# A change to a kernel

A Trainium2 kernel in raw Bass for eight cores. Each change is traced through the code before it is run; then its result is given, and at the end why.

## The inputs

From the reference program:

~~~python
D_MODEL = 1024
BATCH = 1
SEQ = 512
DEPTH = 2
ATT_HEADS = 8
ATT_KV_HEADS = 2
HEAD_DIM = 64
WINDOW = 128
ROT_DIM = HEAD_DIM // 4
ROPE_THETA = 500000.0
SGU_GROUPS = 8
SGU_GROUP_DIM = 64
CHUNK = 128
CONV_WIDTH = 3
CONV_DIM = D_MODEL
D_FF = 2816
PLE_DIM = 256
N_EVEN = (DEPTH + 1) // 2
N_ODD = DEPTH // 2
ALPHA = (2 * DEPTH) ** 0.25
BETA = (8 * DEPTH) ** -0.25
LN_EPS = 1e-5
Q_W = ATT_HEADS * HEAD_DIM
KV_W = ATT_KV_HEADS * HEAD_DIM
SGU_W = SGU_GROUPS * SGU_GROUP_DIM
AB_IN = Q_W + 2 * KV_W + 2 * SGU_W
AB_OUT = Q_W + SGU_W
kernel_name = "hybrid_gmlp_swa_shortconv_deepnorm"
_drawn_inputs = setup_inputs
def setup_inputs(seed: int = 0) -> dict:
    key = jax.random.key(seed)
    ks = jax.random.split(key, 24)
    nrm = jax.random.normal
    f32 = jnp.float32
    x = nrm(ks[0], (BATCH, SEQ, D_MODEL), f32)
    p = nrm(ks[1], (DEPTH, BATCH, SEQ, PLE_DIM), f32)
    offset = jax.random.randint(ks[2], (BATCH, 1), 0, 4096, dtype=jnp.int32)
    positions = offset + jnp.arange(SEQ, dtype=jnp.int32)[None, :]
    ln_g = 1.0 + 0.02 * nrm(ks[3], (DEPTH, 3, D_MODEL), f32)
    ln_b = 0.02 * nrm(ks[4], (DEPTH, 3, D_MODEL), f32)
    ffn_w_gate = nrm(ks[5], (DEPTH, 2, D_MODEL, D_FF), f32) * D_MODEL ** -0.5
    ffn_w_up = nrm(ks[6], (DEPTH, 2, D_MODEL, D_FF), f32) * D_MODEL ** -0.5
    ffn_w_down = nrm(ks[7], (DEPTH, 2, D_FF, D_MODEL), f32) * (D_FF ** -0.5 * BETA)
    ab_w_in = nrm(ks[8], (N_EVEN, D_MODEL, AB_IN), f32) * D_MODEL ** -0.5
    ab_sinks = nrm(ks[9], (N_EVEN, ATT_HEADS), f32)
    sgu_ln_g = 1.0 + 0.02 * nrm(ks[10], (N_EVEN, SGU_W), f32)
    sgu_ln_b = 0.02 * nrm(ks[11], (N_EVEN, SGU_W), f32)
    sgu_w_s = nrm(ks[12], (N_EVEN, SGU_GROUPS, CHUNK, CHUNK), f32) * CHUNK ** -0.5
    sgu_b_s = 1.0 + 0.1 * nrm(ks[13], (N_EVEN, SGU_GROUPS, CHUNK), f32)
    ab_w_out = nrm(ks[14], (N_EVEN, AB_OUT, D_MODEL), f32) * (AB_OUT ** -0.5 * BETA)
    sc_w_in = nrm(ks[15], (N_ODD, D_MODEL, 3 * CONV_DIM), f32) * D_MODEL ** -0.5
    sc_conv_w = nrm(ks[16], (N_ODD, CONV_WIDTH, CONV_DIM), f32) * CONV_WIDTH ** -0.5
    sc_w_out = nrm(ks[17], (N_ODD, CONV_DIM, D_MODEL), f32) * (CONV_DIM ** -0.5 * BETA)
    ple_w_proj = nrm(ks[18], (DEPTH, PLE_DIM, D_MODEL), f32) * PLE_DIM ** -0.5
    ple_w_gate = nrm(ks[19], (DEPTH, D_MODEL, D_MODEL), f32) * D_MODEL ** -0.5
    return {"x": x, "p": p, "positions": positions, "ln_g": ln_g, "ln_b": ln_b,
            "ffn_w_gate": ffn_w_gate, "ffn_w_up": ffn_w_up, "ffn_w_down": ffn_w_down,
            "ab_w_in": ab_w_in, "ab_sinks": ab_sinks, "sgu_ln_g": sgu_ln_g, "sgu_ln_b": sgu_ln_b,
            "sgu_w_s": sgu_w_s, "sgu_b_s": sgu_b_s, "ab_w_out": ab_w_out,
            "sc_w_in": sc_w_in, "sc_conv_w": sc_conv_w, "sc_w_out": sc_w_out,
            "ple_w_proj": ple_w_proj, "ple_w_gate": ple_w_gate}
def setup_inputs(seed=0):
    import zlib
    import numpy as np
    out = dict(_drawn_inputs(seed))
    spreads = {}
    factors = {'ab_sinks': 8.0, 'sgu_ln_g': 8.0, 'sgu_ln_b': 8.0, 'sgu_b_s': 3.789}
    for name, (base, spread) in spreads.items():
        noise = np.random.default_rng([zlib.crc32(name.encode()), seed]).standard_normal(out[name].shape)
        drawn = base * np.exp(spread * noise) if base else spread * noise
        out[name] = __import__('jax').numpy.asarray(drawn.astype(out[name].dtype))
    for name, factor in factors.items():
        out[name] = (out[name] * factor).astype(out[name].dtype)
    return out
~~~

## The kernel

This version passes the check below. Parts that the changes do not touch are left out, as marked.

~~~python
from contextlib import ExitStack
import concourse.bass as bass
import numpy as np
from concourse import mybir
F32 = mybir.dt.float32
F32R = mybir.dt.float32r
I32 = mybir.dt.int32
ALU = mybir.AluOpType
ACT = mybir.ActivationFunctionType
AX = mybir.AxisListType
P = 128
CORES = 8
SEQ = 512
OWN = SEQ // CORES
HALO = 2
MAIN = OWN + HALO
EARLY = 128
WIN = EARLY + MAIN
D = 1024
DT = D // P
HALF = 512
QUADS = 2
QUARTER = 256
PER = DT // QUADS
DEPTH = 2
D_FF = 2816
FT = D_FF // P
FJOBS = FT // 2
# ... lines 29 to 48 left out
    for layer in range(DEPTH):
# ... lines 50 to 59 left out
        for name, count in (("ple_proj", 1), ("ple_gate", 4)):
# ... lines 61 to 64 left out
    slot, after, load = [], [], []
# ... lines 66 to 83 left out
    return c1, c2, float(TWO_PI - c1 - c2)
def build_program(nc, weights, xT, pT, positions, ln_gb, sinks, sgu_gb, sgu_wT, sgu_b, conv_w,
                  consts, att_mask, sgu_mask, starts, outT):
# ... lines 87 to 93 stand in the diff
        return (PARTS[n] - 1) % RING
    ctx = ExitStack()
    with ctx:
        def sb(name, shape, dt=F32):
            return ctx.enter_context(nc.sbuf_tensor(name, shape, dt))
        def sem(name):
            return ctx.enter_context(nc.semaphore(name))
        w_hi = sb("w_hi", [P, RING, SLAB], F32R)
        w_lo, raw = [], []
# ... lines 103 to 123 left out
        pack_hi, pack_lo = o_pack[:, :, 0:OWN], o_pack[:, :, OWN:2 * OWN]
# ... lines 125 to 130 left out
        normed = {"E": nc.alloc_sbuf_tensor_at("normed_E", [P, D], F32, offset=normed_at), "M": sb("normed_M", [P, D])}
        low_rows = nc.alloc_sbuf_tensor_at("low_rows", [P, QUADS, HALF], F32R, offset=normed_at)
# ... lines 133 to 140 left out
        ident_r = sb("ident_r", [P, P], F32R)
# ... lines 142 to 167 left out
        sv = {g: normed["E"][:, i * HALF:(i + 1) * HALF] for i, g in enumerate("EM")}
        su, mixed = (normed["M"][:, i * HALF:(i + 1) * HALF] for i in range(2))
        conv_c = probs[:, :, :, :].rearrange("p g j t -> p (g j t)")[:, 0:D]
# ... lines 171 to 177 stand in the diff
        hi_ready, lo_ready, slab_used = sem("hi_ready"), sem("lo_ready"), sem("slab_used")
        x_loaded = sem("x_loaded")
        head_hi, head_lo = sem("head_hi"), sem("head_lo")
# ... lines 181 to 188 left out
        xT_ready = {g: [sem(f"xT_ready_{g}{h}") for h in range(QUADS)] for g in "EM"}
        x_hi_ready = {g: [sem(f"x_hi_ready_{g}{h}") for h in range(QUADS)] for g in "EM"}
        x_lo_ready = {g: [sem(f"x_lo_ready_{g}{h}") for h in range(QUADS)] for g in "EM"}
        gate_done, wide_copied, wide_summed = sem("gate_done"), sem("wide_copied"), sem("wide_summed")
        wide_silu, wide_ready, wide_hi, wide_lo = (sem(n) for n in ("wide_silu", "wide_ready", "wide_hi", "wide_lo"))
        silu_ready, inner_ready, inner_turned = sem("silu_ready"), sem("inner_ready"), sem("inner_turned")
        inner_hi, inner_lo = sem("inner_hi"), sem("inner_lo")
        tile_done, tile_copied, tile_whole, tile_turned = (sem(n) for n in ("tile_done", "tile_copied", "tile_whole",
# ... lines 197 to 203 stand in the diff
        normed_ready = {g: [sem(f"normed_ready_{g}{h}") for h in range(QUADS)] for g in "EM"}
        x_turned = {g: sem(f"x_turned_{g}") for g in "EM"}
        for by_group in (xT_ready, x_hi_ready, x_lo_ready, var_ready, std_ready, shift_ready, normed_ready, x_turned):
            by_group["O"] = by_group["M"]
# ... lines 208 to 219 left out
        b_ready, b_turned, conv_ready, conv_hi, conv_lo = (sem(n) for n in ("b_ready", "b_turned", "conv_ready",
# ... lines 221 to 224 left out
        TOK = {"E": EARLY, "M": MAIN, "O": OWN}
        AT = {"E": 0, "M": EARLY, "O": EARLY + HALO}
        WIDE_BANKS = ((0, 1), (2, 3))
        UP_BANK, TURN_BANK = (0, 1), 7
        PACKED_UP_BANK = (0, 1, 2)
        FIRST_DOWN_BANKS, DOWN_BANKS = {"E": (4, 5), "M": (6, 7)}, {"M": (1, 3), "O": (3, 5)}
        FIRST_X_BANKS, X_BANKS = {"E": (0, 0, 1), "M": (2, 1, 3)}, {"M": (7, 6, 2), "O": (7, 7, 2)}
        ADDED_BANKS = (7, 2)
        OUT_BANKS = ((3, 5), (3, 4))
        PLE_BANKS, GATE_BANKS = ((4, 5), (4, 1)), (0, 6)
        PLE_GROUP = ("M", "O")
        Q_BANK, SU_BANK, KV_BANKS, SV_BANKS = 6, 7, {"E": 4, "M": 2}, {"E": 5, "M": 3}
        KT_BANK, QT_BANK, SCORE_BANK = 1, 0, (0, 2, 4, 6)
        PT_BANKS, PV_BANK, MIX_BANK, SGUT_BANK = {"E": (0, 2), "M": (4, 6)}, 0, 1, 2
# ... lines 239 to 243 left out
        PACKED, PACKED_FFN = ((1, 1), (1, 2)), (1, 1)
# ... lines 245 to 247 left out
        def groups_of(layer, half):
            return "EM" if (layer, half) == (0, 0) else "M"
        def x_banks(layer, half):
# ... lines 251 to 258 stand in the diff
            return buf[:, k, AT[g]:AT[g] + TOK[g]]
        def quad(buf, h, g):
            return buf[:, h * PER:(h + 1) * PER, AT[g]:AT[g] + TOK[g]]
        def high_cols(g):
            return slice(AT[g], AT[g] + TOK[g]) if g != "O" else slice(0, OWN)
# ... lines 264 to 271 left out
        def tiles(b, n, width, at=0):
            return bank[b][:, at:at + n * width].rearrange("p (k t) -> p k t", k=n)
        def x_tile(banks, d, n):
# ... lines 275 to 281 stand in the diff
                return pack_hi[:, k, :], pack_lo[:, k, :], src[:, :, HALO:MAIN]
            return o_hi[:, k, :], o_lo[:, k, :], src
        block = ctx.enter_context(nc.Block())
        @block.sync
        def _(sp):
            sp.dma_start(x[:, :, :], xT).then_inc(x_loaded, 16)
            for n in range(2):
                sp.dma_start(raw[SLOT[n]][:, :], weights[n]).then_inc(loaded[SLOT[n]], 16)
            for n in range(2, N_SLABS):
                if n >= RAW:
                    sp.wait_ge(slab_used, SLOT_AFTER[n])
                sp.dma_start(raw[SLOT[n]][:, :], weights[n]).then_inc(loaded[SLOT[n]], 16)
                if n == CONST_AT:
                    for dst, src in ((cst[:, :], consts), (pos[:, :], positions), (p_raw[:, :], pT), (gb[:, :, :, :], ln_gb),
                                     (nsink[:, :], sinks.broadcast_to([P, HEADS])), (sbias[0:MAIN, :], sgu_b),
                                     (taps[:, :, :], conv_w), (started[0:MAIN, :], starts)):
                        sp.dma_start(dst, src).then_inc(const_loaded, 16)
                if n == CONST_AT + 2:
                    for dst, src in ((spatial["E"][:, :, :], sgu_wT[0:EARLY]), (spatial["M"][0:MAIN, :, :], sgu_wT[EARLY:WIN]),
# ... lines 301 to 303 left out
                        sp.dma_start(dst, src).then_inc(mixer_loaded, 16)
            for h in range(QUADS):
                sp.wait_ge(xT_ready["M"][h], HALF_STEPS[h] * X_OF["ple", 1])
                sp.dma_start(outT[:, h * PER:(h + 1) * PER, :],
                             x[:, h * PER:(h + 1) * PER, EARLY + HALO:WIN]).then_inc(out_stored, 16)
            sp.wait_ge(out_stored, 16 * QUADS)
# ... lines 310 to 325 left out
            nc.gpsimd.tensor_tensor(sv["E"][:, :], sv["E"][:, :], sgu_gain[:, 0:HALF], ALU.mult).then_inc(v_chain, 1)
            pool.wait_ge(v_chain, 1)
            nc.gpsimd.tensor_tensor(sv["E"][:, :], sv["E"][:, :], sgu_gain[:, HALF:2 * HALF], ALU.add).then_inc(v_normed_E, 1)
        @block.scalar
        def _(act):
            done, warmed = [0], [0]
            def split_to(last):
                for n in range(done[0], min(last + 1, N_SLABS)):
                    done[0] = n + 1
                    if n in DIRECT:
                        continue
                    act.wait_ge(loaded[SLOT[n]], 16 * SLOT_LOAD[n])
                    if PARTS[n] > RING:
                        act.wait_ge(slab_used, SPLIT[PARTS[n] - 1 - RING] + 1)
                    nc.scalar.activation(w_hi[:, ring(n), :], raw[SLOT[n]][:, :], ACT.Copy).then_inc(hi_ready, 1)
# ... lines 341 to 402 left out
            def ffn(layer, half):
                n0, count = FIRST["up", layer, half], FJOBS * (2 * layer + half - 1)
                def inner_high(j):
                    act.wait_ge(inner_turned, count + j + 1)
                    dst, _, src = inner_places(layer, half, j)
                    nc.scalar.activation(dst, src, ACT.Copy).then_inc(inner_hi, 1)
                for j in range(FJOBS):
                    last = n0 + 2 * j + 1
                    split_to(last + 2)
                    act.wait_ge(slab_used, last + 1)
                    if j >= 2:
                        act.wait_ge(inner_ready, count + j - 1)
# ... lines 415 to 422 left out
            def packed_ffn(layer, half):
                n0, count = FIRST["up", layer, half], FJOBS * (2 * layer + half - 1)
                def copy_low(j):
                    act.wait_ge(slab_used, n0 + 2 * j + 2)
                    nc.scalar.activation(low_rows[:, 0, :], bank[PACKED_UP_BANK[j % 3]][:, :], ACT.Copy).then_inc(up_copied, 1)
                def silu(j):
                    act.wait_ge(up_whole, j + 1)
                    if j >= 2:
                        act.wait_ge(inner_ready, count + j - 1)
                    nc.scalar.activation(gate[0:OWN, j % 2, :], bank[PACKED_UP_BANK[j % 3]][0:OWN, 0:256],
                                         ACT.Silu).then_inc(silu_ready, 1)
# ... lines 434 to 440 stand in the diff
                    split_to(n0 + 2 * j + 3)
                    if j > 0:
# ... lines 443 to 450 left out
            def deviation(g, i):
                act.wait_ge(var_ready[g], i + 1)
                nc.scalar.activation(dev[g][0:TOK[g], 0:1], stats2[g][0:TOK[g], 1:2], ACT.Sqrt,
                                     bias=eps[0:TOK[g], 1:2]).then_inc(std_ready[g], 1)
            def normalise(g, i, h, banks):
                n = TOK[g]
                act.wait_ge(shift_ready[g], i + 1)
                nc.scalar.activation(normed[g][0:n, h * HALF:(h + 1) * HALF], sums(g, banks, h), ACT.Identity,
                                     scale=dev[g][0:n, 1:2], bias=shift[g][0:n, :]).then_inc(normed_ready[g][h], 1)
            def refresh(g, i, h, r, banks):
                act.wait_ge(x_turned[g], h + 1 if g == "E" else 3 * i + 3)
# ... lines 462 to 467 left out
                nc.scalar.activation(x_high(slice(h * PER, (h + 1) * PER), g), quad(x, h, g), ACT.Copy).then_inc(x_hi_ready[g][h], 1)
            def norm(layer, which, last, banks, next_func):
                i, r = 3 * layer + which, X_OF[layer, which]
# ... lines 471 to 484 stand in the diff
                    warm(next_func)
                if (layer, which) == (0, 0):
                    split_to(last + 3)
                    deviation("E", i)
                    act.wait_ge(spatial_ready, 2)
                    for h in range(QUADS):
                        normalise("E", i, h, banks)
                    split_to(last + 4)
                    for h in range(QUADS):
                        refresh("E", i, h, r, x_banks(layer, which))
            def attention_mixer():
                kv, sv_first, su_rest, out = (FIRST[n, 0] for n in ("kv", "sv", "su_rest", "mix_out"))
                act.wait_ge(setup_ready, 5)
                for i, g in enumerate("ME"):
                    split_to(sv_first + i)
                    act.wait_ge(*((main_kv_done, 1) if g == "M" else (slab_used, kv + 1)))
                    for head in range(KV):
                        c = slice(head * HEAD_DIM, (head + 1) * HEAD_DIM)
                        nc.scalar.activation(vz[g][0:TOK[g], head, c], bank[KV_BANKS[g]][0:TOK[g], P + c.start:P + c.stop],
                                             ACT.Copy).then_inc(vz_ready, 1)
                split_to(su_rest)
                act.wait_ge(q_turned, 1)
                nc.scalar.activation(qT[:, :, :], tiles(QT_BANK, QT, MAIN), ACT.Copy).then_inc(qT_ready, 1)
# ... lines 508 to 551 left out
                nc.scalar.activation(inner_quad(o_hi, 1), tiles(SGUT_BANK, PER, MAIN), ACT.Copy).then_inc(sguT_hi, 1)
                split_to(out + 3)
            def conv_mixer():
                n0, out = FIRST["conv_in", 1], FIRST["mix_out", 1]
                def copy_out(dst, h, b, last, signal):
                    act.wait_ge(slab_used, last + 1)
                    nc.scalar.activation(dst[0:MAIN, h * HALF:(h + 1) * HALF], bank[b][0:MAIN, :],
                                         ACT.Copy).then_inc(signal, 1)
                def turned_product(h):
                    act.wait_ge(cz_turned, h + 1)
                    nc.scalar.activation(czT[:, h * PER:(h + 1) * PER, HALO:HALO + MAIN], tiles((7, 2)[h], PER, MAIN),
                                         ACT.Copy).then_inc(czT_ready, 1)
                def high(h):
                    act.wait_ge(conv_ready, h + 1)
                    k = slice(h * PER, (h + 1) * PER)
                    nc.scalar.activation(pack_hi[:, k, :], conv_y[:, k, HALO:MAIN], ACT.Copy).then_inc(conv_hi, 1)
# ... lines 568 to 570 left out
                copy_out(conv_c, 1, 3, n0 + 5, c_ready)
                turned_product(0)
                split_to(n0 + 11)
                turned_product(1)
                copy_out(conv_b, 0, 5, n0 + 9, b_ready)
# ... lines 576 to 585 stand in the diff
                    split_to(n0 + 2 * h + 3)
                    act.wait_ge(slab_used, n0 + 2 * h + 2)
                    if packed:
                        nc.scalar.activation(low_rows[:, h, :], bank[GATE_BANKS[h]][:, :], ACT.Copy).then_inc(gate_copied, 1)
                        act.wait_ge(gate_whole, h + 1)
                    nc.scalar.activation(ple_s[0:n, h * HALF:(h + 1) * HALF], bank[GATE_BANKS[h]][0:n, :],
# ... lines 592 to 605 left out
        def _(dve):
            done, chain = [0], [0]
            def link(ins):
                chain[0] += 1
                ins.then_inc(dve_chain, 1)
                dve.wait_ge(dve_chain, chain[0])
            def split_to(last):
                for n in range(done[0], min(last + 1, N_SLABS)):
                    done[0] = n + 1
                    if n in DIRECT:
                        continue
                    dve.wait_ge(hi_ready, PARTS[n])
                    s = ring(n)
                    nc.vector.tensor_tensor(w_lo[SLOT[n]][:, :], raw[SLOT[n]][:, :], w_hi[:, s, :].bitcast(F32),
                                            ALU.subtract).then_inc(lo_ready, 1)
            def low(dst, whole, high, signal):
                nc.vector.tensor_tensor(dst, whole, high.bitcast(F32), ALU.subtract).then_inc(signal, 1)
# ... lines 623 to 670 left out
            def first_ffn():
                def inner_low(f):
                    dve.wait_ge(wide_hi, f + 1)
                    low(first_o_lo[:, f, :], wide[:, f % 2, 0, :], first_o_hi[:, f, :], wide_lo)
# ... lines 675 to 700 left out
            def ffn(layer, half):
                n0, count = FIRST["up", layer, half], FJOBS * (2 * layer + half - 1)
                def inner_low(j):
                    dve.wait_ge(inner_hi, count + j + 1)
                    high, dst, src = inner_places(layer, half, j)
                    low(dst, src, high, inner_lo)
                for j in range(FJOBS):
                    split_to(n0 + 2 * j + 3)
                    if j >= 2:
                        dve.wait_ge(inner_turned, count + j - 1)
                    dve.wait_ge(silu_ready, count + j + 1)
# ... lines 712 to 718 left out
            def packed_ffn(layer, half):
                n0, count = FIRST["up", layer, half], FJOBS * (2 * layer + half - 1)
                def product(j):
                    if j >= 2:
                        dve.wait_ge(inner_turned, count + j - 1)
                    dve.wait_ge(silu_ready, count + j + 1)
# ... lines 725 to 727 left out
                def inner_low(j):
                    dve.wait_ge(inner_hi, count + j + 1)
                    high, dst, src = inner_places(layer, half, j)
                    low(dst, src, high, inner_lo)
                for j in range(FJOBS + 1):
                    split_to(n0 + 2 * j + 3)
                    if j > 0:
                        product(j - 1)
                    split_to(n0 + 2 * j + 4)
# ... lines 737 to 743 stand in the diff
                return ins
            def aggregate(g, parts, signal):
                n = TOK[g]
                nc.vector.bn_aggr(stats2[g][0:n, :], stats6[g][0:n, 0:parts, :]).then_inc(signal, 1)
            def scale_and_shift(g, signal):
                n = TOK[g]
                link(nc.vector.reciprocal(dev[g][0:n, 1:2], dev[g][0:n, 0:1]))
                nc.vector.scalar_tensor_tensor(out=shift[g][0:n, :], in0=stats2[g][0:n, 0:1], scalar=-1.0,
                                               in1=dev[g][0:n, 1:2], op0=ALU.mult, op1=ALU.mult).then_inc(signal, 1)
# ... lines 753 to 757 left out
                nc.vector.tensor_copy(quad(x_hi, h, "M"), quad(x, h, "M")).then_inc(x_hi_ready["M"][h], steps)
                dve.wait_ge(x_hi_ready["M"][h], steps * r)
                nc.vector.tensor_tensor(quad(x_lo, h, "M"), quad(x, h, "M"), quad(x_hi, h, "M").bitcast(F32),
                                        ALU.subtract).then_inc(x_lo_ready["M"][h], steps)
            def sum_statistics(g, banks, h):
                return statistics(g, [(h, sums(g, banks, h))])
            def norm(layer, which, last, banks):
# ... lines 765 to 777 stand in the diff
                whole_sums(0)
                sum_statistics(g, banks, 0)
                whole_sums(1)
                link(sum_statistics(g, banks, 1))
                aggregate(g, QUADS, var_ready[g])
                dve.wait_ge(std_ready[g], i + 1)
                scale_and_shift(g, shift_ready[g])
                src = x_banks(layer, which)[g]
# ... lines 786 to 788 left out
                def normalise(at, size):
                    return nc.vector.tensor_scalar(normed[g][0:n, at:at + size], sums(g, banks, 0)[:, at:at + size],
                                                   stats2[g][0:n, 0:1], dev[g][0:n, 1:2], ALU.subtract, ALU.mult)
                def pair_high(p):
                    dve.wait_ge(xT_ready[g][0], 4 * r - 2 + 2 * p)
                    nc.vector.tensor_copy(x_high(slice(2 * p, 2 * p + 2), g), pair(x, p, g)).then_inc(x_hi_ready[g][0], 1)
                def pair_low(p):
                    dve.wait_ge(x_hi_ready[g][0], 2 * r - 1 + p)
# ... lines 797 to 815 stand in the diff
                    for d in range(PER):
                        if d % 2 == 0:
                            dve.wait_ge(x_turned[g], 3 * i + d // 2 + 1)
# ... lines 819 to 823 left out
                if first:
                    dve.wait_ge(early_summed, 1)
                    sum_statistics("E", banks, 0)
                    link(sum_statistics("E", banks, 1))
                    aggregate("E", QUADS, var_ready["E"])
                    dve.wait_ge(std_ready["E"], 1)
                    scale_and_shift("E", shift_ready["E"])
                    split_to(last + 4)
# ... lines 832 to 838 stand in the diff
                c, sn = (t[0:n, "EM".index(g), :].unsqueeze(1).broadcast_to([n, heads, ROT]) for t in (cos, sin))
                t = rot_tmp[0:n, 0:heads, :]
                nc.vector.tensor_copy(d[:, :, ROT:HEAD_DIM], s[:, :, ROT:HEAD_DIM])
# ... lines 842 to 844 left out
                ins = nc.vector.tensor_tensor(d[:, :, 0:ROT], d[:, :, 0:ROT], t, ALU.add)
                ins.then_inc(signal, 1)
            def attention_mixer():
                q, sv_first, su_rest, out = (FIRST[n, 0] for n in ("q", "sv", "su_rest", "mix_out"))
                dve.wait_ge(table_ready, 4)
                dve.wait_ge(slab_used, q + 2)
# ... lines 851 to 862 left out
                def mask_and_max(b):
                    h, pair = slice(2 * KV * b, 2 * KV * (b + 1)), probs[0:m, :, 2 * b:2 * b + 2, :]
                    for j in (2 * b, 2 * b + 1):
                        dve.wait_ge(scores_done, j + 1)
                        ins = nc.vector.scalar_tensor_tensor(
# ... lines 868 to 891 left out
                    nc.vector.tensor_copy(probsT["M"][0:m, g, :],
                                          bank[PT_BANKS["M"][g]][0:m, 0:QT * MAIN]).then_inc(probsT_M, 1)
# ... lines 894 to 916 left out
            def conv_mixer():
                n0, out, m = FIRST["conv_in", 1], FIRST["mix_out", 1], MAIN
                def gated(h):
                    c = slice(h * HALF, (h + 1) * HALF)
                    dve.wait_ge(c_ready, h + 1)
                    dve.wait_ge(slab_used, n0 + 4 * h + 4)
# ... lines 923 to 925 left out
                def convolve(h, now=range(HALO + 1)):
# ... lines 927 to 929 left out
                    for tap in now:
# ... lines 931 to 933 left out
                        if tap > 0:
                            link(nc.vector.tensor_tensor(y, y, t, ALU.add))
                def gate_out(h):
                    k = slice(h * PER, (h + 1) * PER)
                    y = conv_y[:, k, :]
# ... lines 939 to 946 stand in the diff
                convolve(0, (0, 1))
                split_to(n0 + 8)
# ... lines 949 to 957 left out
            def embedding(layer):
                n0, r, g = FIRST["ple_gate", layer], X_OF["ple", layer], PLE_GROUP[layer]
                n = TOK[g]
                for h in range(QUADS):
                    c = slice(h * HALF, (h + 1) * HALF)
                    split_to(n0 + 3 + (h if g == "O" else 2 * h))
                    dve.wait_ge(sig_ready, QUADS * layer + h + 1)
                    nc.vector.tensor_tensor(ple_t[0:n, c], ple_s[0:n, c], bank[PLE_BANKS[layer][h]][0:n, :],
                                            ALU.mult).then_inc(ple_ready, 1)
                    dve.wait_ge(ple_turned, QUADS * layer + h + 1)
                    nc.vector.tensor_tensor(quad(x, h, g), quad(x, h, g), tiles(ADDED_BANKS[h], PER, n),
                                            ALU.add).then_inc(xT_ready["M"][h], HALF_STEPS[h])
# ... lines 970 to 980 left out
        def _(pe):
# ... lines 982 to 989 left out
                    last = nc.tensor.matmul(bank[b][0:MAIN, :], cols(x, k, "M"), raw[SLOT[n]][:, k * HALF:(k + 1) * HALF],
                                            start=k == 0, stop=False)
# ... lines 992 to 1056 left out
            def packed_x_slab(n, s, b, refresh=None):
                pe.wait_ge(lo_ready, PARTS[n])
                for kk in range(PER):
                    k = s * PER + kk
                    h = k // PER
                    if refresh is not None and h == 0 and k % 2 == 0:
                        pe.wait_ge(x_hi_ready["O"][h], 2 * refresh - 1 + k // 2)
                        pe.wait_ge(x_lo_ready["O"][h], 2 * refresh - 1 + k // 2)
                    elif refresh is not None and k % PER == 0:
                        pe.wait_ge(x_hi_ready["O"][h], refresh)
                        pe.wait_ge(x_lo_ready["O"][h], refresh)
                    last = two_passes(bank[b], x_pack(k), x_parts[:, k, 0, 0:OWN], n, slice(kk * HALF, (kk + 1) * HALF), k == 0, k == DT - 1)
                last.then_inc(slab_used, 1)
            def add_low_rows(b, i, signal):
                nc.tensor.matmul(bank[b][0:OWN, :], ident_r[:, OWN:2 * OWN], low_rows[:, i, :],
                                 start=False, stop=True,
                                 skip_group_check=True).then_inc(signal, 1)
# ... lines 1074 to 1077 left out
            def packed_slab(n, d, slabs, banks):
                pe.wait_ge(lo_ready, PARTS[n])
                for h in range(QUADS):
                    for kk in range(2):
# ... lines 1082 to 1087 stand in the diff
                return nc.tensor.transpose(out, src, ident[0:n, 0:n])
            def down(layer, half, ready, between):
                n0, banks = FIRST["down", layer, half], DOWN_BANKS
                for d in range(FT // 2):
# ... lines 1092 to 1097 left out
            def first_down():
                n0 = FIRST["down", 0, 0]
                def turn_tile(d):
                    pe.wait_ge(tile_whole, d + 1)
                    h, c = d // PER, slice((d % PER) * P, (d % PER + 1) * P)
                    for g, signal in (("M", half_summed if d == PER - 1 else main_summed), ("E", early_summed)):
                        last = nc.tensor.transpose(bank[FIRST_DOWN_BANKS[g][h]][0:TOK[g], c],
                                                   wide[:, d % 2, 0, AT[g]:AT[g] + TOK[g]], ident)
                        if d == DT - 1 or (d == PER - 1 and g == "M"):
                            last.then_inc(signal, 1)
# ... lines 1108 to 1110 left out
                pe.wait_ge(wide_summed, 2 * FT - 2)
# ... lines 1112 to 1168 left out
            def ffn(layer, half, refresh, late=None):
                n0, count = FIRST["up", layer, half], FJOBS * (2 * layer + half - 1)
# ... lines 1171 to 1178 left out
                for j in range(FJOBS):
                    if j >= 2:
                        pe.wait_ge(inner_ready, count + j - 1)
# ... lines 1182 to 1184 left out
                down(layer, half, lambda d: pe.wait_ge(inner_lo, count + d + 1), lambda: turn_inner(FJOBS - 1))
            def packed_ffn(layer, half, refresh):
                n0, down0, count = FIRST["up", layer, half], FIRST["down", layer, half], FJOBS * (2 * layer + half - 1)
# ... lines 1188 to 1190 left out
                def turn_inner(j):
                    pe.wait_ge(inner_ready, count + j + 1)
                    if j >= 1:
                        pe.wait_ge(inner_lo, count + j)
# ... lines 1195 to 1198 left out
                for j in range(FJOBS):
                    if j >= 3:
                        pe.wait_ge(inner_ready, count + j - 2)
                    packed_x_slab(n0 + 2 * j, 0, PACKED_UP_BANK[j % 3], refresh if j == 0 else None)
                    if j > 0:
                        make_whole(j - 1)
# ... lines 1205 to 1219 stand in the diff
            def turn_x(g, i, banks, between=None):
                n = TOK[g]
                for p in range(PER):
                    h = p // 2
                    pe.wait_ge(normed_ready[g][h], 1 if g == "E" else 2 * i + 1 + p if h == 0 else i + 1)
                    for d in (2 * p, 2 * p + 1):
                        last = turn(x_tile(banks[g], d, n), normed[g][0:n, d * P:(d + 1) * P], n)
                    if p != 2 and (g != "E" or p % 2):
                        last.then_inc(x_turned[g], 1)
                    if between is not None and p == 0:
                        between()
            def norm(layer, which, between=None):
                pe.wait_ge(p_hi_ready, 1)
# ... lines 1233 to 1239 stand in the diff
                q, su_first, kv, sv_first, su_rest, out = (FIRST[n, 0] for n in ("q", "su", "kv", "sv", "su_rest", "mix_out"))
                m, r = MAIN, X_OF[0, 0]
                x_job(q, {"M": Q_BANK}, r)
                turn_x("E", 0, FIRST_X_BANKS)
                x_slab(su_first, 0, {"M": SU_BANK}, "M").then_inc(slab_used, 1)
                x_slab(kv, 0, KV_BANKS, "M", 2 * P).then_inc(main_kv_done, 1)
                x_slab(kv, 0, KV_BANKS, "E", 2 * P, r).then_inc(slab_used, 1)
# ... lines 1247 to 1254 left out
                x_slab(sv_first, 0, SV_BANKS, "M").then_inc(slab_used, 1)
# ... lines 1256 to 1264 left out
                last.then_inc(slab_used, 1)
                x_slab(su_rest, 1, {"M": SU_BANK}, "M").then_inc(slab_used, 1)
# ... lines 1267 to 1304 left out
            def conv_mixer():
# ... lines 1306 to 1319 left out
                x_job(n0 + 2, {"M": 1})
                x_job(n0 + 4, {"M": 3})
                turn_cz(0)
# ... lines 1323 to 1335 stand in the diff
                pe.wait_ge(p_lo_ready, 1)
                for kk, h in parts:
                    c = slice((layer * PLE_T + kk + 1) * MAIN - tokens, (layer * PLE_T + kk + 1) * MAIN)
                    last = three_passes(bank[PLE_BANKS[layer][h]][0:tokens, :], p_hi[:, c], p_lo[:, c], n,
                                        slice(kk * D + h * HALF, kk * D + (h + 1) * HALF), kk == 0, kk == PLE_T - 1)
                if (PLE_T - 1, QUADS - 1) in parts:
                    last.then_inc(slab_used, 1)
            def embedding(layer):
                n0, g = FIRST["ple_gate", layer], PLE_GROUP[layer]
                m = TOK[g]
                def turn_added(h):
                    pe.wait_ge(ple_ready, QUADS * layer + h + 1)
# ... lines 1348 to 1367 left out
            for layer in range(DEPTH):
# ... lines 1369 to 1379 left out
                    ffn(layer, 1, X_OF[layer, 1])
                if layer == 0:
# ... lines 1382 to 1389 stand in the diff
    return first, max(first, 0), OWN * (core + 1)
def masks_of(core):
# ... lines 1392 to 1402 left out
def kernel(x, p, positions, ln_g, ln_b, ffn_w_gate, ffn_w_up, ffn_w_down, ab_w_in, ab_sinks, sgu_ln_g,
# ... lines 1404 to 1406 left out
    def slabs(w):
# ... lines 1408 to 1419 left out
    for layer in range(DEPTH):
# ... lines 1421 to 1450 left out
    def core_inputs(core):
# ... lines 1452 to 1469 left out
        own = {
# ... lines 1471 to 1484 left out
~~~

## The check

Each version is built for the chip and then run in the instruction-level simulator with its race detector on. The run must end, and the outputs must be finite and agree with the reference within bounds. A version can fail by a data race, a semaphore race, a deadlock, NaN or inf, wrong values, a read of memory that it has not written, or a refusal by the build. The simulator fills memory that was never written with NaN and refuses most reads of bytes that still belong to an earlier tile.

## Change 1, to the kernel above

~~~diff
--- before.py
+++ after.py
@@ -87,7 +87,8 @@
     FIRST, N_SLABS = plan_slabs()
     GROWN_AT = FIRST["down", 0, 0] + FT // 2
     SLOT, SLOT_AFTER, SLOT_LOAD = plan_slots(N_SLABS, GROWN_AT)
-    DIRECT = {FIRST["q", 0], FIRST["up", 0, 1], FIRST["ple_gate", 0], FIRST["up", 1, 0], FIRST["conv_in", 1]}
+    DIRECT = {FIRST["q", 0], FIRST["up", 0, 1], FIRST["ple_gate", 0], FIRST["up", 1, 0], FIRST["conv_in", 1],
+              FIRST["mix_out", 1] + 2, FIRST["mix_out", 1] + 3, FIRST["down", 1, 1] + FT // 2 - 1}
     SPLIT = [n for n in range(N_SLABS) if n not in DIRECT]
     PARTS = [sum(m <= n for m in SPLIT) for n in range(N_SLABS)]
     def ring(n):
@@ -171,7 +172,7 @@
         conv_cz, conv_b = sgu_gain, normed["M"]
         czT = sb("czT", [P, DT, HALO + MAIN])
         conv_y, conv_t = spatial["E"], spatial["M"]
-        fold, whole = conv_c, conv_cz
+        last_inner = conv_y[:, 0:2, 0:OWN]
         ple_s, ple_t = conv_c, conv_cz
         bank = [ctx.enter_context(nc.psum_tensor(f"bank{b}", [P, 512], F32)) for b in range(8)]
         loaded = [sem(f"loaded{s}") for s in range(RAW + GROWN)]
@@ -197,7 +198,7 @@
                                                                            "tile_turned"))
         early_summed = sem("early_summed")
         half_summed, main_summed = sem("half_summed"), sem("main_summed")
-        low_copied = sem("low_copied")
+        low_summed, low_copied = sem("low_summed"), sem("low_copied")
         var_ready = {g: sem(f"var_ready_{g}") for g in "EM"}
         std_ready = {g: sem(f"std_ready_{g}") for g in "EM"}
         shift_ready = {g: sem(f"shift_ready_{g}") for g in "EM"}
@@ -251,8 +252,9 @@
             return FIRST_X_BANKS if (layer, half) == (0, 0) else X_BANKS
         def down_banks(layer, half):
             return FIRST_DOWN_BANKS if (layer, half) == (0, 0) else DOWN_BANKS
-        IDLE_BANK, BETWEEN_TURNS, AFTER_TURN, WARM_START = 0, 3, 14, 26
-        BEFORE_TURN = {(0, 1): 19, (0, 2): 1, (1, 0): 19, (1, 1): 38, (1, 2): 20}
+        IDLE_BANK, BETWEEN_TURNS, WARM_START = 0, 3, 26
+        AFTER_TURN = {(1, 1): 14, (1, 2): 8}
+        BEFORE_TURN = {(0, 1): 19, (0, 2): 1, (1, 0): 19, (1, 1): 17, (1, 2): 1}
         FIRST_BEFORE_TURN, FIRST_IDLE_BANK = 20, 0
         PIECE = SLAB // HEAD
         def cols(buf, k, g):
@@ -275,7 +277,7 @@
             b = banks[0 if d < 2 else 1 if d < PER else 2]
             return bank[b][:, d % PER * n:(d % PER + 1) * n]
         def sums(g, banks, h):
-            return whole[0:OWN, h * HALF:(h + 1) * HALF] if g == "O" else bank[banks[g][h]][0:TOK[g], :]
+            return bank[banks[g][h]][0:TOK[g], :]
         def inner_places(layer, half, j):
             k, src = slice(2 * j, 2 * j + 2), tiles(TURN_BANK, 2, MAIN)
             if (layer, half) == PACKED_FFN:
@@ -434,7 +436,7 @@
                 def inner_high(j):
                     act.wait_ge(inner_turned, count + j + 1)
                     dst, _, src = inner_places(layer, half, j)
-                    nc.scalar.activation(dst, src, ACT.Copy).then_inc(inner_hi, 1)
+                    nc.scalar.activation(dst if j < FJOBS - 1 else last_inner, src, ACT.Copy).then_inc(inner_hi, 1)
                 for j in range(FJOBS + 1):
                     if j > 0:
                         copy_low(j - 1)
@@ -471,14 +473,13 @@
                 g = "O" if (layer, which) in PACKED else "M"
                 split_to(last + (2 if g == "O" or (layer, which) == (0, 0) else 3))
                 if g == "O":
-                    for h, (signal, count) in enumerate(((half_summed, i + 1), (slab_used, last + 1))):
+                    low_last = last - (2 if which == 1 else 1)
+                    for h, (signal, count) in enumerate(((low_summed, which), (slab_used, low_last + 1))):
                         act.wait_ge(signal, count)
-                        nc.scalar.activation(fold[0:OWN, h * HALF:(h + 1) * HALF], bank[banks[g][h]][OWN:2 * OWN, :],
-                                             ACT.Copy).then_inc(low_copied, 1)
+                        nc.scalar.activation(low_rows[:, h, :], bank[banks[g][h]][:, :], ACT.Copy).then_inc(low_copied, 1)
+                    split_to(last + (4 if which == 1 else 3))
                 deviation(g, i)
                 normalise(g, i, 1, banks)
-                if g == "O":
-                    split_to(last + 3)
                 refresh(g, i, 1, r, x_banks(layer, which))
                 if next_func is not None:
                     split_to(last + 4)
@@ -576,10 +577,8 @@
                 split_to(out + 1)
                 high(0)
                 copy_out(conv_b, 1, 6, n0 + 11, b_ready)
-                split_to(out + 2)
-                high(1)
+                split_to(out + 3)
                 warm(ACT.Sqrt)
-                split_to(out + 3)
             def embedding(layer):
                 n0, n, packed = FIRST["ple_gate", layer], TOK[PLE_GROUP[layer]], PLE_GROUP[layer] == "O"
                 for h in range(QUADS):
@@ -737,7 +736,6 @@
                     if j > 1:
                         inner_low(j - 2)
                 split_to(FIRST["down", layer, half] + 4)
-                inner_low(FJOBS - 1)
             def statistics(g, parts):
                 for i, part in parts:
                     ins = nc.vector.bn_stats(stats6[g][0:TOK[g], i, :], part)
@@ -765,13 +763,9 @@
                 i, r, first = 3 * layer + which, X_OF[layer, which], (layer, which) == (0, 0)
                 g = "O" if (layer, which) in PACKED else "M"
                 n = TOK[g]
-                split_to(last + (1 if g == "O" else 3 if which == 2 else 2))
+                split_to(last + (4 - which if g == "O" else 3 if which == 2 else 2))
                 def whole_sums(h):
-                    if g == "O":
-                        dve.wait_ge(low_copied, QUADS * PACKED.index((layer, which)) + h + 1)
-                        link(nc.vector.tensor_tensor(sums(g, banks, h), bank[banks[g][h]][0:OWN, :],
-                                                     fold[0:OWN, h * HALF:(h + 1) * HALF], ALU.add))
-                    elif h == 0:
+                    if h == 0:
                         dve.wait_ge(half_summed, i + 1)
                     else:
                         dve.wait_ge(*((main_summed, 1) if first else (slab_used, last + 1)))
@@ -797,19 +791,19 @@
                     k = slice(2 * p, 2 * p + 2)
                     low(x_low(k, g), pair(x, p, g), x_high(k, g), x_lo_ready[g][0])
                 if g == "O":
-                    normalise(0, HALF).then_inc(normed_ready[g][0], 2)
-                    if which == 2:
-                        split_to(last + 2)
-                    dve.wait_ge(x_turned[g], 3 * i + 2)
+                    for p in range(2):
+                        normalise(p * QUARTER, QUARTER).then_inc(normed_ready[g][0], 1)
+                    dve.wait_ge(x_turned[g], 3 * i + 1)
                     scale_tile(0)
                     scale_tile(1).then_inc(xT_ready[g][0], 2)
+                    dve.wait_ge(x_turned[g], 3 * i + 2)
                     scale_tile(2)
                     pair_high(0)
                     scale_tile(3).then_inc(xT_ready[g][0], 2)
                     pair_low(0)
                     pair_high(1)
                     pair_low(1)
-                    split_to(last + (3 if which == 2 else 2))
+                    split_to(last + 3)
                 else:
                     for p in range(2):
                         normalise(p * QUARTER, QUARTER).then_inc(normed_ready[g][0], 1)
@@ -832,7 +826,7 @@
                     for h in range(QUADS):
                         dve.wait_ge(x_hi_ready["E"][h], r)
                         low(quad(x_lo, h, "E"), quad(x, h, "E"), quad(x_hi, h, "E"), x_lo_ready["E"][h])
-                split_to(last + (2 if g == "O" else 3))
+                split_to(last + 3)
             def rotate(dst, src, g, heads, signal):
                 n = TOK[g]
                 s, d = (t.rearrange("p (h e) -> p h e", h=heads) for t in (src, dst))
@@ -939,8 +933,9 @@
                     dve.wait_ge(b_turned, h + 1)
                     nc.vector.scalar_tensor_tensor(out=y, in0=y, scalar=MIX_SCALE, in1=tiles((0, 1)[h], PER, MAIN),
                                                    op0=ALU.mult, op1=ALU.mult).then_inc(conv_ready, 1)
-                    dve.wait_ge(conv_hi, h + 1)
-                    low(pack_lo[:, k, :], y[:, :, HALO:MAIN], pack_hi[:, k, :], conv_lo)
+                    if h == 0:
+                        dve.wait_ge(conv_hi, 1)
+                        low(pack_lo[:, k, :], y[:, :, HALO:MAIN], pack_hi[:, k, :], conv_lo)
                 split_to(n0 + 5)
                 gated(0)
                 split_to(n0 + 7)
@@ -1082,6 +1077,20 @@
                         k, c = 2 * d + kk, slice(kk * D + h * HALF, kk * D + (h + 1) * HALF)
                         last = two_passes(bank[banks[h]], o_pack[:, k, :], pack_hi[:, k, :], n, c, k == 0, k == 2 * slabs - 1)
                     if d == slabs - 1 and h == 0:
+                        last.then_inc(low_summed, 1)
+                last.then_inc(slab_used, 1)
+            def whole_slab(n, own, banks, folded, final):
+                pe.wait_ge(loaded[SLOT[n]], 16 * SLOT_LOAD[n])
+                for h in range(QUADS):
+                    if folded is not None:
+                        pe.wait_ge(low_copied, QUADS * folded + h + 1)
+                        nc.tensor.matmul(bank[banks[h]][0:OWN, :], ident_r[:, OWN:2 * OWN], low_rows[:, h, :],
+                                         start=False, stop=False, skip_group_check=True)
+                    for kk in range(2):
+                        c = slice(kk * D + h * HALF, kk * D + (h + 1) * HALF)
+                        last = nc.tensor.matmul(bank[banks[h]][0:OWN, :], own(kk), raw[SLOT[n]][:, c], start=False,
+                                                stop=final and kk == 1, skip_group_check=True)
+                    if final and h == 0:
                         last.then_inc(half_summed, 1)
                 last.then_inc(slab_used, 1)
             def turn(out, src, n, width=P):
@@ -1205,15 +1214,18 @@
                     if j > 1:
                         turn_inner(j - 2)
                     packed_x_slab(n0 + 2 * j + 1, 1, PACKED_UP_BANK[j % 3], refresh if j == 0 else None)
-                for d in range(FT // 2):
+                slabs = FT // 2 - 1
+                for d in range(slabs):
                     pe.wait_ge(inner_lo, count + d + 1)
-                    packed_slab(down0 + d, d, FT // 2, DOWN_BANKS["O"])
+                    packed_slab(down0 + d, d, slabs, DOWN_BANKS["O"])
                     if d == 0:
                         make_whole(FJOBS - 1)
                         turn_inner(FJOBS - 2)
                         add_packed_x(DOWN_BANKS["O"])
                     if d == 2:
                         turn_inner(FJOBS - 1)
+                pe.wait_ge(inner_hi, count + FJOBS)
+                whole_slab(down0 + slabs, lambda kk: last_inner[:, kk, :], DOWN_BANKS["O"], 1, True)
             def keep_warm(products, b=IDLE_BANK):
                 for _ in range(products):
                     nc.tensor.matmul(bank[b][:, 0:DEPTH * PLE_T * MAIN], ident_r[:, :], p_hi[:, :], start=True, stop=True)
@@ -1233,7 +1245,9 @@
                 keep_warm(BEFORE_TURN[layer, which])
                 if (layer, which) in PACKED:
                     turn_x("O", 3 * layer + which, X_BANKS)
-                    keep_warm(AFTER_TURN)
+                    if between is not None:
+                        between()
+                    keep_warm(AFTER_TURN[layer, which])
                 else:
                     turn_x("M", 3 * layer + which, X_BANKS, between or (lambda: keep_warm(BETWEEN_TURNS)))
             def attention_mixer():
@@ -1323,13 +1337,15 @@
                 x_job(n0 + 6, {"M": 4})
                 x_job(n0 + 8, {"M": 5}, between=lambda: turn_cz(1))
                 x_job(n0 + 10, {"M": 6}, between=lambda: turn_b(0))
-                for d in range(4):
-                    if d % 2 == 0:
-                        pe.wait_ge(conv_lo, d // 2 + 1)
-                    packed_slab(out + d, d, 4, OUT_BANKS[1])
+                pe.wait_ge(conv_lo, 1)
+                for d in range(2):
+                    packed_slab(out + d, d, 2, OUT_BANKS[1])
                     if d == 0:
                         turn_b(1)
                         add_x({"O": OUT_BANKS[1]}, "O")
+                pe.wait_ge(conv_ready, 2)
+                for d in (2, 3):
+                    whole_slab(out + d, lambda kk: conv_y[:, 2 * d + kk, HALO:MAIN], OUT_BANKS[1], 0 if d == 2 else None, d == 3)
             def embedding_products(layer, parts):
                 n, tokens = FIRST["ple_proj", layer], TOK[PLE_GROUP[layer]]
                 pe.wait_ge(lo_ready, PARTS[n])
@@ -1382,8 +1398,8 @@
                     embedding_products(layer, ((0, 0), (1, 0), (0, 1)))
                     norm(layer, 2, lambda: embedding_products(layer, ((1, 1),)))
                 else:
-                    embedding_products(layer, ((0, 0), (1, 0), (0, 1), (1, 1)))
-                    norm(layer, 2)
+                    embedding_products(layer, ((0, 0), (1, 0), (0, 1)))
+                    norm(layer, 2, lambda: embedding_products(layer, ((1, 1),)))
                 turn_last = embedding(layer)
 def window(core):
     first = OWN * core - HALO - EARLY
~~~

### Trace

1. The hunks, in order.
- `DIRECT` gains three slabs: mix_out 1 +2 and +3, and down (1,1) +10.
- `fold, whole` go. `last_inner = conv_y[:, 0:2, 0:OWN]` arrives.
- Semaphore `low_summed` is added.
- `AFTER_TURN` and `BEFORE_TURN` counts change. `sums` always names a bank.
- ACT `inner_high` writes `last_inner` for j = 10.
- ACT norm copies whole banks into `low_rows`, and its split points move.
- ACT conv drops `high(1)`. DVE packed_ffn drops `inner_low(FJOBS - 1)`.
- DVE norm drops the fold add, normalises group "O" in two quarters, and waits `x_turned` 3i+1 before `scale_tile(0)`.
- DVE `gate_out` makes a low part only for h = 0.
- PE gains `whole_slab`. packed_ffn and conv use it for their last slabs.
- PE norm runs `between` after the "O" turn. The layer 1 embedding products are split around the norm.

2. `last_inner`: who writes it, and does the shape fit? For `PACKED_FFN` the source is `src[:, :, HALO:MAIN]`, two tiles of 64 columns. `conv_y[:, 0:2, 0:64]` has the same shape. ACT writes it with `.then_inc(inner_hi, 1)`, and PE runs `pe.wait_ge(inner_hi, count + FJOBS)` before `whole_slab`. The earlier use of conv_y by the conv slabs is far back on PE, and its results had to pass through norm (1,1). This closes.

3. `whole_slab` operands. `raw[SLOT[n]]` was loaded by DMA, and `pe.wait_ge(loaded[SLOT[n]], 16 * SLOT_LOAD[n])` stands first. The stationary operand is 128 by 64 and the output is `bank[...][0:OWN, :]`, 512 columns, which is one bank. An existing matmul already pairs `cols(x, k, "M")` with raw in the same way. In the conv, d = 2 takes conv_y tiles 4, 5 and d = 3 takes 6, 7, after `conv_ready` reaches 2. This closes.

4. Fold counts. For (1,1), `low_summed` reaches 1 at the second packed slab (d = 1, h = 0). ACT waits for `which` = 1, and for h = 1 waits slab_used at `last - 2 + 1`, which is out+2. It then gives low_copied 1 and 2, which `folded` 0 waits for. For (1,2), `slabs` = 10. `low_summed` reaches 2 at d = 9, low_last = down0+9, and low_copied 3 and 4 match `QUADS * 1 + h + 1`.

PE cannot write a bank while ACT copies it, because the fold matmul waits `low_copied` for that h. The additions of x come at d = 0, before the copy. `half_summed` still rises once per norm, at the final slab. The selector `ident_r[:, OWN:2 * OWN]` puts rows 64 to 127 onto rows 0 to 63, as `add_low_rows` does. This closes.

5. Split look-ahead. ACT now calls `split_to(last + 4)` before `deviation` in norm (1,1). In SPLIT the tail is out, out+1, last+1, last+2, last+3, last+4. With RING = 4 the last one waits for out+1, which is used by then. With RING = 3 it would wait for last+1, the first up slab, which needs the refreshed x that follows `deviation`. The value of RING stands in the lines left out, so this stays open. In (1,2), last+3 is the third split after down0+9, which needs only RING of 3.

6. DVE removals. `inner_low(10)` has no remaining waiter: the packed loop waits `inner_lo` up to count+10, which `inner_low(9)` gives. `conv_lo` is now raised once and PE waits 1. `conv_hi` is raised once and waited once. The removed `whole_sums` additions took their `low_copied` waits with them. The sums now come from the banks after `half_summed` i+1 and `slab_used` last+1. This closes.

7. `normed_ready` for "O". The old code raised it by 2 after one half-width normalise. The new code raises it by 1 after each of two quarters. PE's `turn_x` waits `2 * i + 1 + p` for p = 0, 1, so with i = 4 it waits 9 and then 10. The total per norm is unchanged, and each quarter holds exactly the two tiles that the pair turns. As counts, this closes.

8. `x_turned` for "O". `turn_x` raises it after p = 0, p = 1 and p = 3, so with i = 4 to 13, 14 and 15. The old DVE waited 3i+2 = 14 before `scale_tile(0)`. The new one does this:
 `dve.wait_ge(x_turned[g], 3 * i + 1)`, then `scale_tile(0)`, `scale_tile(1)`, then the wait for 3i+2.
Which bank holds tiles 0 and 1, and what does PE write next? `x_tile` gives `banks[0 if d < 2 else 1 if d < PER else 2]`. X_BANKS for "O" is `(7, 7, 2)`, and no hunk alters it. So d = 0 and 1 go to bank 7 columns 0 to 127, and d = 2 and 3 go to bank 7 columns 128 to 255. For "M" the tuple is `(7, 6, 2)`, with a separate bank for the second pair.

9. The order by hand, i = 4:
- DVE issues quarter 0 (normed_ready 9) and quarter 1 (10).
- PE turns d = 0, 1 into bank 7 and raises x_turned to 13.
- DVE passes its wait for 13 and starts `scale_tile(0)`. The body is left out, but `src = x_banks(layer, which)[g]` names its banks, and the transposed tile is what it must take.
- PE needs only normed_ready 10, which does not depend on any scale_tile, and turns d = 2, 3 into bank 7.

No `between` is passed to `turn_x` for "O", and no PE wait on `xT_ready` stands in its loop. So DVE reads of bank 7 and PE writes to bank 7 are unordered, on the same partitions. The columns are disjoint, but the Trainium skill's PSUM page says that two engines on one bank and quadrant at once collide whatever the address, with wrong reads as the result. The old wait for 14 kept them apart. The same happens in norm (1,2), i = 5, with counts 16 and 17.

10. Remaining places. `between` for (1,2) now adds part (1,1) into bank 1 after the turn, while bank 7 and bank 2 are read, so it meets neither. x_turned is complete before it. Keep-warm writes bank 0, which those DVE reads do not use.

11. Weighing. The fold, the counts and `last_inner` hold. The ring question depends on a constant left out. The early wait with `(7, 7, 2)` is a defect in printed lines: PE's transposes of tiles 2 and 3 share bank 7 with DVE's reads of tiles 0 and 1, with nothing between them. The forecast is a PSUM bank conflict in norm (1,1). The lesser possibility is a deadlock there, if RING is 3.

Verdict before the run: it fails with a data race (chance of passing: 14 in 100).

### Result

The version failed with a data race.

~~~text
PsumBankConflict: PSUM bank conflict (core 0): PE WRITE(bank7) and the earlier DVE READ(bank7) both use PSUM bank 7, partitions 0-31, and nothing orders them: the earlier instruction is DVE instruction #433 and engine PE is only synchronized with DVE instructions through #431.
Prior Instruction I-2442 : DVE TensorScalarPtr out=[dt.float32@x_set+324:[[1552, 128], [1, 64]]] in=[dt.float32@bank7_set+64:[[512, 128], [1, 64]], dt.float32@gb_set+33:[[96, 128], [1, 1]], dt.float32@gb_set+81:[[96, 128], [1, 1]]] op0=AluOpType.mult reverse0=False op1=AluOpType.add reverse1=False apply_transpose=False is_tensor_scalar_addr=False is_scalar_tensor_tensor=False is_tensor_tensor_scan=False negate_second_output=False  update:S[xT_ready_M0]+=2
Current Instruction I-5590 :  PE Matmult wait:S[normed_ready_M0]>=10 out=[dt.float32@bank7_set+128:[[512, 128], [1, 64]]] in=[dt.float32@cst_set:[[136, 64], [1, 64]], dt.float32@normed_M_set+256:[[1024, 64], [1, 128]]] start_tensor_calc=True stop_tensor_calc=True is_transpose=True tile_size=(64, 128) tile_position=(0, 0) 
~~~

## Trying a fix

Steps 8 and 9 of the trace found this fault. The message's DVE read at bank7+64 is `scale_tile(1)`, and its PE write at bank7+128, behind `normed_ready_M0` >= 10, is the turn of tile 2 in norm (1,1). A separate bank for the second pair keeps the early start in both norms.

~~~diff
--- before.py
+++ after.py
@@ -230,5 +230,5 @@
         PACKED_UP_BANK = (0, 1, 2)
         FIRST_DOWN_BANKS, DOWN_BANKS = {"E": (4, 5), "M": (6, 7)}, {"M": (1, 3), "O": (3, 5)}
-        FIRST_X_BANKS, X_BANKS = {"E": (0, 0, 1), "M": (2, 1, 3)}, {"M": (7, 6, 2), "O": (7, 7, 2)}
+        FIRST_X_BANKS, X_BANKS = {"E": (0, 0, 1), "M": (2, 1, 3)}, {"M": (7, 6, 2), "O": (7, 6, 2)}
         ADDED_BANKS = (7, 2)
         OUT_BANKS = ((3, 5), (3, 4))
~~~

Tiles 2 and 3 now go to bank 6, so PE leaves bank 7 while DVE reads tiles 0 and 1; the wait for 3i+2 guards bank 6. Its conv contents were consumed through `b_ready`, and the gate in bank 6 starts after the refreshed x. No count changes. The run got past `deviation` in norm (1,1), which eases the ring doubt. A left-out use of bank 6 or a later fault in norm (1,2) remains possible. Chance of passing: 82 in 100.

The patched version passed the check.

The pass confirms that a separate bank for tiles 2 and 3 removes the conflict; the patched version was not run on a chip. It cures the fault in norms (1,1) and (1,2), which share the tuple, adds no wait and keeps the early start. It gives up only that bank 6 stayed free there. The forecast's reading of bank 6, "the gate in bank 6 starts after the refreshed x", leans partly on left-out lines.

## Why change 1 failed

The deciding rule comes from the message and from the Trainium skill's PSUM page: two engines must be ordered per bank and quadrant, whatever the columns.

Before the change, `(7, 7, 2)` stood too, but DVE waited for `3 * i + 2`, after both pairs were turned.

By that page a chip is harmed when the accesses overlap: a collision error, and reads that mostly return wrong data. Not run.

The trace in hindsight. The forecast of a bank conflict in norm (1,1) was right. Steps 8 and 9 decided it, with the bank, the counts 13 and 14, and the missing wait.

Step 9 rested on the left-out body of `scale_tile`; the message's DVE read of bank 7 confirms the inference. Step 5 rested on the unprinted `RING` and left a deadlock open for a value of 3. The patched version keeps those `split_to` lines and ends, so that doubt is settled for the real value. The second place named, norm (1,2) with counts 16 and 17, is likely the same race; the patched version has it in neither norm, since both take the "O" tuple.

To carry over. When a change lets one engine start using part of a PSUM bank earlier, check whether another engine's remaining accesses go to that same bank and partition quadrant, even in other columns, and which wait orders them.
